# A change to a kernel

A Trainium2 kernel in raw Bass. Each change is traced through the code before it is run; then its result is given, and at the end why.

## The inputs

From the reference program:

~~~python
D_MODEL = 1024
BATCH = 1
SEQ = 1024
DEPTH = 1
CHUNK = 64
HEAD_DIM = 64
HEAD_UNIT = D_MODEL // (4 * HEAD_DIM)
SB_HEADS = HEAD_UNIT
DIFF_HEADS = HEAD_UNIT
CA_HEADS = HEAD_UNIT
SB_WIDTH = SB_HEADS * HEAD_DIM
DIFF_WIDTH = DIFF_HEADS * 2 * HEAD_DIM
CA_WIDTH = CA_HEADS * HEAD_DIM
MIX_WIDTH = SB_WIDTH + DIFF_WIDTH + CA_WIDTH
QKV_WIDTH = 3 * MIX_WIDTH
Q_BLOCK = 128
CA_LEFT_CHUNKS = 8
CA_BAND = (CA_LEFT_CHUNKS + 1) * CHUNK
CA_REL_CLIP = 128
T5_BUCKETS = 32
T5_MAX_DIST = 256
N_GROUPS = 4
EXPERTS_PER_GROUP = 8
N_EXPERTS = N_GROUPS * EXPERTS_PER_GROUP
TOP_K_INNER = 2
D_EXPERT = 512
MOE_BLOCK = 128
EPS = 1e-6
kernel_name = "hybrid_sb_diff_chunk_hmoe"
_drawn_inputs = setup_inputs
def setup_inputs(seed: int = 0) -> dict:
    key = jax.random.key(seed)
    ks = jax.random.split(key, 20)
    f32 = jnp.float32
    def nrm(k, shape, scale):
        return jax.random.normal(k, shape, f32) * scale
    return {
        'x': nrm(ks[0], (BATCH, SEQ, D_MODEL), 1.0),
        't5_bias': nrm(ks[1], (T5_BUCKETS, DIFF_HEADS), 0.1),
        'attn_norm': 1.0 + nrm(ks[2], (DEPTH, D_MODEL), 0.02),
        'w_in': nrm(ks[3], (DEPTH, D_MODEL, QKV_WIDTH), D_MODEL ** -0.5),
        'diff_qk_norm': 1.0 + nrm(ks[4], (DEPTH, 2, HEAD_DIM), 0.02),
        'diff_lambda': nrm(ks[5], (DEPTH, 4, HEAD_DIM), 0.1),
        'diff_subln': 1.0 + nrm(ks[6], (DEPTH, 2 * HEAD_DIM), 0.02),
        'ca_qk_norm': 1.0 + nrm(ks[7], (DEPTH, 2, HEAD_DIM), 0.02),
        'ca_rel_bias': nrm(ks[8], (DEPTH, 2 * CA_REL_CLIP + 1, CA_HEADS), 0.1),
        'w_out': nrm(ks[9], (DEPTH, MIX_WIDTH, D_MODEL), MIX_WIDTH ** -0.5),
        'ffn_norm': 1.0 + nrm(ks[10], (DEPTH, D_MODEL), 0.02),
        'router_group_w': nrm(ks[11], (DEPTH, D_MODEL, N_GROUPS), D_MODEL ** -0.5),
        'router_group_b': nrm(ks[12], (DEPTH, N_GROUPS), 0.01),
        'router_expert_w': nrm(ks[13], (DEPTH, D_MODEL, N_EXPERTS), D_MODEL ** -0.5),
        'router_expert_b': nrm(ks[14], (DEPTH, N_EXPERTS), 0.01),
        'expert_w_gate': nrm(ks[15], (DEPTH, N_EXPERTS, D_MODEL, D_EXPERT), D_MODEL ** -0.5),
        'expert_w_up': nrm(ks[16], (DEPTH, N_EXPERTS, D_MODEL, D_EXPERT), D_MODEL ** -0.5),
        'expert_w_down': nrm(ks[17], (DEPTH, N_EXPERTS, D_EXPERT, D_MODEL), D_EXPERT ** -0.5),
    }
def setup_inputs(seed=0):
    import zlib
    import numpy as np
    out = dict(_drawn_inputs(seed))
    spreads = {}
    factors = {'ca_qk_norm': 8.0,
     'ca_rel_bias': 20.58,
     'router_group_b': 12.213,
     'router_expert_b': 15.423,
     'diff_subln': 3.133,
     'ffn_norm': 3.533}
    for name, (base, spread) in spreads.items():
        noise = np.random.default_rng([zlib.crc32(name.encode()), seed]).standard_normal(out[name].shape)
        drawn = base * np.exp(spread * noise) if base else spread * noise
        out[name] = __import__('jax').numpy.asarray(drawn.astype(out[name].dtype))
    for name, factor in factors.items():
        out[name] = (out[name] * factor).astype(out[name].dtype)
    return out
~~~

## The kernel

This version passes the check below. Parts that the changes do not touch are left out, as marked.

~~~python
import math
from contextlib import ExitStack
import numpy as np
import concourse.bass as bass
from concourse import mybir
ALU = mybir.AluOpType
ACT = mybir.ActivationFunctionType
AX = mybir.AxisListType
F32 = mybir.dt.float32
F32R = mybir.dt.float32r
BF16 = mybir.dt.bfloat16
I32 = mybir.dt.int32
U32 = mybir.dt.uint32
P = 128
BANK = 512
# ... lines 16 to 19 left out
HEAD = 64
# ... lines 21 to 23 left out
BAND = 4
TOP = 2
# ... lines 26 to 43 left out
def hybrid_block(nc, x, t5_bias, attn_norm, w_in, diff_qk_norm, diff_lambda, diff_subln, ca_qk_norm,
                 ca_rel_bias, w_out, ffn_norm, group_w, group_b, expert_w, expert_b, w_gate, w_up, w_down, out):
    _, S, D = x.shape
    QKV = w_in.shape[2]
    NE, _, DE = w_gate.shape[1:]
    NG = group_w.shape[2]
    EG = NE // NG
    T = S // P
    KD = D // P
    KE = DE // P
    CH = QKV // BANK
    NR = NG + NE
    NB = NE + TOP * S // P
    SBW = D // 4
# ... lines 58 to 61 left out
    SB_PAIRS, DF_PAIRS, CA_PAIRS = SBW // P, 2 * SBW // P, SBW // P
# ... lines 63 to 70 left out
    y_rows = nc.dram_tensor("y_rows", [TOP * S, D], F32).ap()
    with ExitStack() as ctx:
        def sb(name, shape, dt=F32):
            return ctx.enter_context(nc.sbuf_tensor(name, shape, dt))
        def sem(name):
            return ctx.enter_context(nc.semaphore(name))
        ARENA = 49152
        arena = sb("arena", [P, ARENA])
# ... lines 79 to 84 stand in the diff
            if dt != F32:
                v = v.bitcast(dt)
            if len(dims) == 1:
                return v
            names = "abcd"[:len(dims)]
            sizes = {c: d for c, d in zip(names[1:], dims[1:])}
            return v.rearrange(f"p ({' '.join(names)}) -> p {' '.join(names)}", **sizes)
        proj = part(0, T, QKV)
        x_all = part(16384, T, D)
        aT_hi = rounded("aT_hi", 24576, KD, S)
        merged = part(24576, T, D)
# ... lines 96 to 103 left out
        lam_in = part(4 * QKV + 3 * BANK + CA_LINE + 1, 4 * HEAD)
        lam_junk = part(4 * QKV + 3 * BANK + CA_LINE + 1 + 4 * HEAD, HEAD)
        lines_in = part(5 * QKV - 304, T5_BUCKETS + 2 * CLIP + 1)[0:NH]
        q_stage, k_stage = part(32768, T, P), part(33792, T, P)
        squares = part(32768, 2, T, P)
        qT_hi, qT_lo = rounded("qT_hi", 34816, S), rounded("qT_lo", 35840, S)
        kT_hi, kT_lo = rounded("kT_hi", 36864, S), rounded("kT_lo", 37888, S)
        df_bias = part(38912, S)
# ... lines 112 to 142 stand in the diff
        subln = sb("subln", [P, 2 * HEAD])
        qk_gain = sb("qk_gain", [P, 4])
        lam_sum = sb("lam_sum", [P, 2])
# ... lines 146 to 192 left out
        blk_end = sb("blk_end", [P, NE])
        blk_start = sb("blk_start", [P, NE])
        rank = sb("rank", [P, TOP, T])
        rank_i = sb("rank_i", [P, TOP, T], I32)
        hi_i = sb("hi_i", [P, TOP, T], I32)
        lo_i = sb("lo_i", [P, TOP, T], I32)
        hi_f = sb("hi_f", [P, TOP, T])
        lo_f = sb("lo_f", [P, TOP, T])
        first_blk = sb("first_blk", [P, TOP, T])
        blk = sb("blk", [P, TOP, T])
        empty = sb("empty", [P, NB])
# ... lines 204 to 210 stand in the diff
        def banks(first, n):
            return psum[:, first:first + n, :].rearrange("p a b -> p (a b)")
        s_const = sem("s_const")
        s_ident = sem("s_ident")
        s_waits_met = sem("s_waits_met")
        s_pool_const = sem("s_pool_const")
        s_lines_in = sem("s_lines_in")
        s_lines = sem("s_lines")
        s_lines_out = sem("s_lines_out")
        s_dve_const = sem("s_dve_const")
        s_lam_sum = sem("s_lam_sum")
        s_lam_exp = sem("s_lam_exp")
        s_lam = sem("s_lam")
        s_x = [sem(f"s_x{i}") for i in range(4)]
        n_sq = sem("n_sq"); n_ms = sem("n_ms"); n_rstd = sem("n_rstd"); n_a = sem("n_a")
        n_tp = sem("n_tp"); n_aT_act = sem("n_aT_act"); n_aT_dve = sem("n_aT_dve")
        n_aT_lo = n_aT_dve
        w_landed = [sem(f"w_landed{i}") for i in range(2)]
        w_hi = sem("w_hi"); w_lo = sem("w_lo"); w_half_used = sem("w_half_used")
        acc_ready = sem("acc_ready"); acc_act = sem("acc_act"); acc_dve = sem("acc_dve")
        def attention_sems(kind):
# ... lines 232 to 236 left out
            used = {"sb": set(names) - {"squared", "qk_ms_ready", "qk_rstd_ready", "bias_landed", "bias_ready",
                                        "summed", "inverse", "mixed", "yd_ready", "yd_ss_ready", "yd_ms_ready",
                                        "yd_rstd_ready", "merged_ready"},
                    "df": set(names) - {"abs_done", "exp_done", "lp_ready", "sp_ready", "sp_masked", "scanned",
                                        "w_exp"},
                    "ca": set(names) - {"abs_done", "exp_done", "lp_ready", "sp_ready", "sp_masked", "scanned",
                                        "w_exp", "mixed", "yd_ready", "yd_ss_ready", "yd_ms_ready",
# ... lines 244 to 250 stand in the diff
        c_fT_act = sem("c_fT_act"); c_fT_dve = sem("c_fT_dve"); c_lg = sem("c_lg"); c_logits = sem("c_logits")
# ... lines 252 to 263 stand in the diff
            def __init__(self, kind, s, q, k, v, o, pairs):
                self.kind, self.s, self.q, self.k, self.v, self.o, self.pairs = kind, s, q, k, v, o, pairs
                self.units = 2 * T
                self.results = T if kind == "df" else 2 * T
            def tile(self, r):
                return r if self.kind == "df" else r // 2
            def keys(self, t):
                first = max(0, t - BAND) if self.kind == "ca" else 0
# ... lines 272 to 279 left out
        DF = Plan("df", DFS, DF_Q, DF_K, DF_V, DF_O, DF_PAIRS)
        CA = Plan("ca", CAS, CA_Q, CA_K, CA_V, CA_O, CA_PAIRS)
        def cols(first, p, width=P, step=P):
            return bass.ds(p * step + first, width)
        def wait_alone(eng, semaphore, value):
            eng.wait_ge(semaphore, value)
            eng.sem_inc(s_waits_met, 1)
        def wait_slot(eng, a, p, r, slots):
            back = r - slots if r >= slots else max(i for i in range(a.results) if i % slots == r % slots)
            g = len(a.groups(back)) - 1
            before, per = a.group_no(g, back)
# ... lines 291 to 293 left out
        def _(sp):
# ... lines 295 to 301 left out
            for h in range(2):
                sp.dma_start(w_in_ring[:, h, :, :], w_in_tiles[h, :, :, 0:BANK]).then_inc(w_landed[h], 16)
            with sp.Fori(1, CH) as c:
                for h in range(2):
# ... lines 306 to 309 left out
                    sp.dma_start(w_in_ring[:, h, :, :], w_in_tiles[h, :, :, bass.ds(c * BANK, BANK)]).then_inc(w_landed[h], 16)
            def bias_loads(a, line, tiles):
                with sp.Fori(0, a.pairs) as p:
                    sp.wait_ge(a.s["z_read"], p * a.units + 2)
                    for m, tile in enumerate(tiles):
                        src = bass.AP(line.tensor, (p * len(tiles) + m) * line.shape[1], [[1, P], [1, tile.shape[1]]])
                        sp.dma_start(tile, src).then_inc(a.s["bias_landed"], 16)
            sp.wait_ge(n_a, T)
            sp.dma_start(attn_gain[:, :], ffn_norm.to_broadcast([P, D])).then_inc(s_gain, 16)
            sp.wait_ge(s_lines_out, 32)
            sp.wait_ge(acc_act, (CH + 1) * T // 2)
# ... lines 321 to 355 stand in the diff
            for i in range(4):
                sp.wait_ge(s_y[i], 48)
# ... lines 358 to 364 left out
        def _(pe):
            for a in (SB, DF, CA):
# ... lines 367 to 374 stand in the diff
                    last = pe.transpose(psum[:, first_bank + k // 4, (k % 4) * P:(k % 4 + 1) * P],
                                        src[:, k * P:(k + 1) * P], ident[:, :])
                return last
            with pe.Fori(0, T // 2) as i:
# ... lines 379 to 383 left out
            def split_product(out, pairs, start, stop):
                n = 0
                for l_hi, l_lo, r_hi, r_lo in pairs:
                    for lhs, rhs in ((l_hi, r_hi), (l_hi, r_lo), (l_lo, r_hi)):
                        last = pe.matmul(out, lhs, rhs, start=start and n == 0,
                                         stop=stop and n == 3 * len(pairs) - 1)
                        n += 1
                return last
            pe.wait_ge(n_aT_act, 2 + T)
            pe.wait_ge(n_aT_lo, 2 + T)
            with pe.Fori(0, CH) as c:
                for h in range(2):
                    pe.wait_ge(w_lo, c * 2 + (h + 1))
                    for t in range(T):
                        if h == 0:
                            pe.wait_ge(acc_act if t % 2 == 0 else acc_dve, c * (T // 2) + (t // 2 + 1))
                        rows = range(h * KD // 2, (h + 1) * KD // 2)
# ... lines 401 to 418 left out
            def logits_of(a, p, u):
                t, m = u // 2, u % 2
                first, n = a.keys(t)
                pe.wait_ge(a.s["z_read"], p * a.units + (u + 1))
                rows = slice(HEAD * m, HEAD * (m + 1))
# ... lines 424 to 430 left out
            def transpose_weights(a, p, r, weights):
                pe.wait_ge(a.s["p_ready"], p * a.results + (r + 1))
                groups = a.groups(r)
                for g, tiles in enumerate(groups):
                    before, per = a.group_no(g, r)
# ... lines 436 to 440 left out
            def result_of(a, p, r):
                first, n = a.keys(a.tile(r))
# ... lines 443 to 446 left out
                for g, tiles in enumerate(groups):
                    before, per = a.group_no(g, r)
# ... lines 449 to 474 left out
            pe.wait_ge(DFS["merged_ready"], DF.pairs * DF.results)
# ... lines 476 to 484 left out
            pe.wait_ge(CAS["o_read"], 2 + CA.pairs * CA.results)
            def merged_tile(i, j):
# ... lines 487 to 502 stand in the diff
                transpose_tile(f_buf[:, j % 2, :], 4).then_inc(c_ftp, 1)
            def router_tile(i, j):
                pe.wait_ge(c_fT_act, i * 2 + (j + 1))
                pe.wait_ge(c_fT_dve, i * 2 + (j + 1))
# ... lines 507 to 513 stand in the diff
            with pe.Fori(0, T // 2 - 1) as i:
                for j in (1, 2):
# ... lines 516 to 534 left out
            pe.wait_ge(r_vals, 1)
# ... lines 536 to 543 left out
            def gather_tp(b):
                pe.wait_ge(xg_landed, b * 16 + 16)
                for k in range(KD):
# ... lines 547 to 589 stand in the diff
            act.sem_inc(n_sq, 1)
            act.sem_inc(c_sq, 1)
            act.sem_inc(acc_act, T // 2)
            for a in (SB, DF, CA):
                act.sem_inc(a.s["pt_sb0"], 1)
            act.sem_inc(SBS["o_read"], 2)
            act.sem_inc(c_mT_act, 1)
            act.sem_inc(y_act, 1)
# ... lines 598 to 652 left out
            def copy_pt0(a, p, r):
                before, per = a.group_no(0, r)
# ... lines 655 to 718 left out
            act.wait_ge(DFS["merged_ready"], DF.pairs * DF.results)
            def ca_pair(p, after):
                high_qk(CA, p, qk_gain[:, 2:3], qk_gain[:, 3:4])
                for s in range(CA.units + 2):
                    if s >= 2:
                        copy_pt0(CA, p, s - 2)
                    if s < CA.units:
# ... lines 726 to 731 stand in the diff
            act.wait_ge(CAS["o_read"], 2 + CA.pairs * CA.results)
# ... lines 733 to 739 stand in the diff
                act.activation(out_junk, h2[:, bass.ds(i * 2 + j, 1), :].rearrange("p a b -> p (a b)"), ACT.Square,
                               accum_out=ss[:, bass.ds(i * 2 + j, 1)]).then_inc(c_sq, 1)
            def store_f(i, j):
                act.wait_ge(c_f, i * 2 + (j + 1))
                act.wait_ge(c_fsaved, i * 32 + 16 * (j + 2))
                act.dma_start(f_rows[bass.ds(i * 2 * P + j * P, P), :], f_buf[:, j % 2, :]).then_inc(c_fsaved, 16)
            def copy_fT(i, j):
                act.wait_ge(c_ftp, i * 2 + (j + 1))
                act.copy(fT[:, 0:4, :], psum[:, 4, :].rearrange("p (a b) -> p a b", a=4)).then_inc(c_fT_act, 1)
# ... lines 749 to 761 left out
            copy_fT(T // 2 - 1, 1)
            act.wait_ge(r_gexp_in, 1)
# ... lines 764 to 798 stand in the diff
            dve.sem_inc(acc_dve, T // 2)
            for a in (SB, DF, CA):
                dve.sem_inc(a.s["pt_sb1"], 1)
                dve.sem_inc(a.s["z_read"], 2)
            for a in (DF, CA):
                dve.sem_inc(a.s["o_read"], 2)
                dve.sem_inc(a.s["qk_ms_ready"], 2)
            dve.sem_inc(c_mT_dve, 1)
            dve.sem_inc(c_h2, 2)
            dve.sem_inc(c_logits, 1)
            dve.sem_inc(y_dve, 1)
            dve.memset(ones[:, :], 1.0)
            dve.memset(mhalf[:, :], -0.5).then_inc(s_dve_const, 1)
            def low_aT(t):
                high = aT_hi[:, :, t * P:(t + 1) * P]
# ... lines 814 to 867 left out
            def copy_pt1(a, p, r):
                if len(a.groups(r)) < 2:
                    return
                before, per = a.group_no(1, r)
# ... lines 872 to 882 left out
            def biased(a, p, u, slot, stat, m, tile):
                t = u // 2
                first, n = a.keys(t)
# ... lines 886 to 892 left out
                dve.wait_ge(a.s["bias_landed"], p * 16 * len(tiles) + 16 * len(tiles))
# ... lines 894 to 974 left out
            dve.wait_ge(DFS["merged_ready"], DF.pairs * DF.results)
            def ca_pair(p, after):
                low_qk(CA, p, qk_gain[:, 2:3], qk_gain[:, 3:4])
                mask_bias(CA, p, ca_bias)
                dve.wait_ge(CAS["bias_ready"], p + 1)
                for s in range(CA.units + 3):
# ... lines 981 to 985 left out
                    if 1 <= s <= CA.units:
                        dve.wait_ge(CAS["p_ready"], p * CA.units + s)
# ... lines 988 to 993 stand in the diff
                        dve.wait_ge(CAS["inverse"], p * CA.results + (r + 1))
                        dve.tensor_scalar(merged[:, r // 2, cols(CA_O + HEAD * (r % 2), p, HEAD)],
                                          psum[:, 6 + r % 2, 0:HEAD], inv[:, r % 4, 0:1], None, ALU.mult) \
                            .then_inc(CAS["o_read"], 1)
            with dve.Fori(0, CA.pairs - 1) as p:
                ca_pair(p, (CA, p + 1))
            ca_pair(CA.pairs - 1, None)
            def row(tensor, i, j):
                return tensor[:, bass.ds(i * 2 + j, 1), :].rearrange("p a b -> p (a b)")
            dve.wait_ge(CAS["o_read"], 2 + CA.pairs * CA.results)
            dve.wait_ge(s_pool_const, 1)
            dve.wait_ge(s_gain, 32)
            dve.wait_ge(s_x_again, 32)
# ... lines 1007 to 1014 stand in the diff
                    dve.wait_ge(c_acc, i * 4 + (2 * j + n + 5))
                    dve.tensor_tensor(half, psum[:, 2 + n, :], half, ALU.add).then_inc(c_h2, 1)
            def copy_fT(i, j):
                dve.wait_ge(c_ftp, i * 2 + (j + 1))
                dve.tensor_copy(fT[:, 4:8, :], psum[:, 5, :].rearrange("p (a b) -> p a b", a=4)).then_inc(c_fT_dve, 1)
# ... lines 1020 to 1027 left out
            def router_logits(i, j):
                dve.wait_ge(c_lg, i * 2 + (j + 1))
                dve.tensor_tensor(row(logits, i, j), psum[:, 6, 0:NR], b_r[:, :], ALU.add).then_inc(c_logits, 1)
# ... lines 1031 to 1048 left out
            def step(ins, told=None):
                if told is not None:
                    ins.then_inc(told, 1)
                    dve.wait_ge(told, 1)
                else:
                    steps[0] += 1
                    ins.then_inc(r_dve, 1)
                    dve.wait_ge(r_dve, steps[0])
            def over(ap, axis, n):
                dims = [list(d) for d in ap.ap]
# ... lines 1059 to 1116 left out
            for c in range(TOP):
                step(dve.tensor_tensor(pos_hot[:, c, :, :], over(iota_f[:, :], 0, T), over(lo_f[:, c, :], 1, P),
                                       ALU.is_equal))
                step(dve.tensor_tensor(blk_hot[:, c, :, :], over(iota_f[:, 0:NB], 0, T), over(blk[:, c, :], 1, NB),
                                       ALU.is_equal))
# ... lines 1122 to 1128 stand in the diff
            dve.wait_ge(r_rows, 1)
            told = psum[:, 2, 0:3 * NB].rearrange("p (a b) -> p a b", a=3)
            step(dve.tensor_scalar(empty[:, :], told[:, 0, :], 0.0, 65536.0, ALU.is_equal, ALU.mult))
            step(dve.scalar_tensor_tensor(empty[:, :], told[:, 0, :], 1.0, empty[:, :], ALU.subtract, ALU.add))
            step(dve.scalar_tensor_tensor(row_f[:, 0, :], told[:, 1, :], float(P), empty[:, :], ALU.mult, ALU.add))
# ... lines 1134 to 1164 stand in the diff
                                         ALU.add).then_inc(f_part, 1)
                dve.wait_ge(f_part, t + 1)
# ... lines 1167 to 1169 left out
        def _(pool):
            pool.sem_inc(c_fsaved, 32)
# ... lines 1172 to 1199 left out
            def stage_plain(a, p, n):
                first, stage = ((a.q, q_stage), (a.k, k_stage))[n]
# ... lines 1202 to 1206 left out
            def stage_normed(a, p, part_no):
                n, h = part_no // 2, part_no % 2
                first, stage = ((a.q, q_stage), (a.k, k_stage))[n]
# ... lines 1210 to 1243 left out
            def df_pair(p, after):
                for s in range(T + 4):
                    if 3 <= s < T + 3:
                        t = s - 3
                        pool.wait_ge(DFS["yd_ms_ready"], p * T + (t + 1))
                        pool.tensor_tensor(yd_rstd[:, t % 2:t % 2 + 1], yd_ms[:, t % 2:t % 2 + 1], mhalf[:, 0:1],
                                           ALU.pow).then_inc(DFS["yd_rstd_ready"], 1)
                    if s == 3:
                        pool.wait_ge(DFS["k_tp"], p + 1)
# ... lines 1253 to 1257 left out
            df_pair(DF.pairs - 1, (CA, 0))
            pool.wait_ge(DFS["merged_ready"], DF.pairs * DF.results)
            with pool.Fori(0, CA.pairs - 1) as p:
                pool.wait_ge(CAS["k_tp"], p + 1)
                root_mean_squares(CA, p + 1)
                for n in range(4):
                    stage_normed(CA, p + 1, n)
# ... lines 1265 to 1278 stand in the diff
                    inverse_root(i, j)
            for j in range(2):
# ... lines 1281 to 1286 left out
            def gather(b):
                pool.tensor_copy(tok_col[:, :], row_i[:, 0, bass.ds(b, 1)]).then_inc(tok_ready, 1)
                wait_alone(pool, tok_ready, b + 1)
                pool.indirect_dma_start(out=xg, out_offset=None, in_=f_rows,
                                        in_offset=bass.IndirectOffsetOnAxis(ap=tok_col[:, 0:1], axis=0),
                                        bounds_check=S - 1, oob_is_err=False).then_inc(xg_landed, 16)
            def scatter(b):
                pool.wait_ge(y_act, b + 2)
                pool.wait_ge(y_dve, b + 2)
# ... lines 1296 to 1300 left out
            last_b = pool.value_load(last_i[0:1, 0:1], min_val=NE - 1, max_val=NB - 2)
# ... lines 1302 to 1331 left out
~~~

## The check

Each version is built for the chip and then run in the instruction-level simulator with its race detector on. The run must end, and the outputs must be finite and agree with the reference within bounds. A version can fail by a data race, a semaphore race, a deadlock, NaN or inf, wrong values, a read of memory that it has not written, or a refusal by the build. The simulator fills memory that was never written with NaN and refuses most reads of bytes that still belong to an earlier tile.

## Change 1, to the kernel above

~~~diff
--- before.py
+++ after.py
@@ -79,6 +79,8 @@
         arena_at = nc.sbuf_base - 4 * ARENA
         def rounded(name, first, *dims):
             return nc.alloc_sbuf_tensor_at(name, [P, *dims], F32R, offset=arena_at + 4 * first)
+        def whole(name, first, *dims):
+            return nc.alloc_sbuf_tensor_at(name, [P, *dims], F32, offset=arena_at + 4 * first)
         def part(first, *dims, dt=F32):
             n = int(np.prod(dims)) * (2 if dt == BF16 else 4) // 4
             v = arena[:, first:first + n]
@@ -112,31 +114,35 @@
         ca_bias = [part(39936, CA_W), part(48128, CA_W)]
         work = part(40960, 6, S)
         pt_sb = part(47104, 2, BANK)
-        w_out_sb = part(0, KD, D)
+        w_out_in = whole("w_out_in", 0, T, QKV)[:, :, 0:D]
+        w_out_r = rounded("w_out_r", 0, T, QKV)
+        w_out_lo, w_out_hi = w_out_r[:, :, 0:D], w_out_r[:, :, D:2 * D]
+        m_stage = [part((6 + i) * QKV + 2 * D, D) for i in range(2)]
+        out_junk = part(5 * QKV + 2 * D, D)
         h2 = part(32768, T, D)
-        m_stage = part(22528, 2, D)
-        mT = part(40960, 2, KD, P)
-        f_buf = part(43008, 2, D)
-        fT = part(45056, KD, P)
-        out_junk = part(46080, D)
-        gu_ring = part(0, 2, KD, 2 * DE)
-        gu_first = part(8192, KD, 2 * DE)
-        dn_ring = part(2 * KD * 2 * DE, 3, KE, D)
+        mT_hi = [rounded(f"mT_hi{i}", 40960 + i * D, KD, P) for i in range(2)]
+        mT_lo = [rounded(f"mT_lo{i}", 43008 + i * D, KD, P) for i in range(2)]
+        f_buf = part(45056, 2, D)
+        fT = part(47104, KD, P)
+        UNITS = 6
+        unit_in = [part(u * 4096, KE, BANK) for u in range(UNITS)]
+        unit_lo_w = [rounded(f"unit_lo_w{u}", u * 4096, KE, BANK) for u in range(UNITS)]
+        unit_hi_w = [rounded(f"unit_hi_w{u}", u * 4096 + 2048, KE, BANK) for u in range(UNITS)]
         xg = part(40960, D)
-        xT = part(41984, KD, P)
-        silu = part(43008, DE)
-        hid = part(43520, DE)
-        hT = part(44032, KE, P)
-        y_sb = part(44544, D)
+        xT_hi, xT_lo = rounded("xT_hi", 41984, KD, P), rounded("xT_lo", 43008, KD, P)
+        hT_hi, hT_lo = rounded("hT_hi", 44032, KE, P), rounded("hT_lo", 44544, KE, P)
+        y_sb = part(45056, D)
+        silu = part(46080, DE)
+        hid = part(46592, DE)
         pos_hot = part(28672, TOP, T, P, dt=BF16)
         blk_hot = part(29696, TOP, T, NB)
         blk_vals = part(30464, TOP, T, 3 * NB, dt=BF16).rearrange("p c t (a b) -> p c t a b", a=3)
         hot = part(31616, TOP, T, NE)
         picked = part(32128, TOP, T, NE)
-        be_cmp = part(45568, NB, NE)[0:1]
-        e_all = part(47104, T, NG, EG)
-        row_f = part(47488, 2, NB)
-        logits = part(47616, T, NR)
+        be_cmp = part(24576, NB, NE)[0:1]
+        e_all = part(48128, T, NG, EG)
+        row_f = part(48384, 2, NB)
+        logits = part(48480, T, NR)
         y_tiles = part(0, T, TOP, D)
         ident = sb("ident", [P, P])
         attn_gain = sb("attn_gain", [P, D])
@@ -204,7 +210,7 @@
         row_i = sb("row_i", [P, 2, NB], I32)
         be_f = sb("be_f", [1, NB])
         be_i = sb("be_i", [1, NB], I32)
-        last_i = sb("last_i", [1, 1], I32)
+        last_i = sb("last_i", [1, 2], I32)
         tok_col = sb("tok_col", [P, 1], I32)
         row_col = sb("row_col", [P, 1], I32)
         psum = ctx.enter_context(nc.psum_tensor("psum", [P, 8, BANK], F32))
@@ -244,7 +250,7 @@
                                         "yd_rstd_ready", "merged_ready"}}[kind]
             return {n: sem(f"{kind}_{n}") for n in names if n in used}
         SBS, DFS, CAS = attention_sems("sb"), attention_sems("df"), attention_sems("ca")
-        s_wout = sem("s_wout"); s_x_again = sem("s_x_again")
+        s_wout = sem("s_wout"); c_w_hi = sem("c_w_hi"); c_w_lo = sem("c_w_lo"); s_x_again = sem("s_x_again")
         c_stage = sem("c_stage"); c_tp = sem("c_tp"); c_mT_act = sem("c_mT_act"); c_mT_dve = sem("c_mT_dve")
         c_acc = sem("c_acc"); c_h2 = sem("c_h2"); c_sq = sem("c_sq"); c_ms = sem("c_ms"); c_rstd = sem("c_rstd")
         c_f = sem("c_f"); c_fsaved = sem("c_fsaved"); c_ftp = sem("c_ftp")
@@ -252,12 +258,14 @@
         r_dve = sem("r_dve"); r_gexp_in = sem("r_gexp_in"); r_gexp = sem("r_gexp"); r_esec_in = sem("r_esec_in")
         r_esec = sem("r_esec"); r_hot = sem("r_hot"); r_counted = sem("r_counted"); r_vals = sem("r_vals")
         r_rows = sem("r_rows"); r_table = sem("r_table"); r_idx = sem("r_idx"); s_gain = sem("s_gain")
-        gate_landed = sem("gate_landed"); up_landed = sem("up_landed"); down_landed = sem("down_landed")
+        unit_landed = [(w_landed[0], CH), (w_landed[1], CH), (DFS["bias_landed"], DF_PAIRS),
+                       (CAS["bias_landed"], 2 * CA_PAIRS), (s_wout, 1), (sem("unit_landed5"), 0)]
+        unit_hi = sem("unit_hi"); unit_lo = sem("unit_lo"); unit_used = sem("unit_used")
         tok_ready = sem("tok_ready"); row_ready = sem("row_ready"); xg_zero = sem("xg_zero"); xg_landed = sem("xg_landed")
         x_tp = sem("x_tp"); xT_act = sem("xT_act"); xT_dve = sem("xT_dve")
-        g_ready = sem("g_ready"); u_ready = sem("u_ready"); silu_ready = sem("silu_ready")
+        silu_ready = sem("silu_ready"); hT_high = sem("hT_high")
         h_ready = sem("h_ready"); h_tp = sem("h_tp"); hT_ready = sem("hT_ready")
-        y_ready = sem("y_ready"); y_act = sem("y_act"); y_dve = sem("y_dve"); y_stored = sem("y_stored")
+        y_act = sem("y_act"); y_dve = sem("y_dve"); y_stored = sem("y_stored")
         s_y = s_x
         f_part = sem("f_part"); f_out = sem("f_out"); out_stored = sem("out_stored")
         class Plan:
@@ -321,35 +329,36 @@
             sp.wait_ge(acc_dve, (CH + 1) * T // 2)
             bias_loads(DF, t5_line, [df_bias])
             bias_loads(CA, ca_line, ca_bias)
+            sp.wait_ge(DFS["merged_ready"], DF.pairs * DF.results)
+            sp.dma_start(w_out_in, w_out[0].rearrange("(k p) n -> p k n", p=P)).then_inc(s_wout, 16)
             sp.wait_ge(CAS["o_read"], 2 + CA.pairs * CA.results)
-            sp.dma_start(w_out_sb, w_out[0].rearrange("(k p) n -> p k n", p=P)).then_inc(s_wout, 16)
             for j in range(2):
                 half = T // 2 * P
                 sp.dma_start(h2[:, j * (T // 2):(j + 1) * (T // 2), :],
                              x_rows[j * half:(j + 1) * half, :].rearrange("(t p) d -> p t d", p=P)).then_inc(s_x_again, 16)
-            sp.dma_start(gu_first[:, :, 0:DE], w_gate[0, 0].rearrange("(k p) n -> p k n", p=P)).then_inc(gate_landed, 16)
-            sp.dma_start(gu_first[:, :, DE:2 * DE], w_up[0, 0].rearrange("(k p) n -> p k n", p=P)).then_inc(up_landed, 16)
-            sp.dma_start(dn_ring[:, 0, :, :], w_down[0, 0].rearrange("(k p) n -> p k n", p=P)).then_inc(down_landed, 16)
+            def load_unit(u, e):
+                if u < 4:
+                    src = (w_gate, w_up)[u // 2][0, e, :, :].rearrange("(h k p) n -> h p k n", p=P, h=2)[u % 2]
+                else:
+                    src = w_down[0, e, :, :].rearrange("(k p) n -> p k n", p=P)[:, :, (u - 4) * BANK:(u - 3) * BANK]
+                sp.dma_start(unit_in[u], src).then_inc(unit_landed[u][0], 16)
+            sp.wait_ge(c_acc, 4 + 2 * T)
+            for u in range(4):
+                load_unit(u, 0)
             sp.wait_ge(r_idx, 1)
-            sp.wait_ge(c_acc, 4 + 2 * T)
             last_b = sp.value_load(last_i[0:1, 0:1], min_val=NE - 1, max_val=NB - 2)
             with sp.Fori(1, last_b + 1) as b:
-                e = sp.value_load(be_i[0:1, bass.ds(b, 1)], min_val=0, max_val=NE - 1)
-                slot = (b + 1) % 2
-                sp.wait_ge(xg_landed, b * 16 + 16)
-                wait_alone(sp, u_ready, b)
-                sp.wait_ge(gate_landed, b * 16)
-                sp.dma_start(gu_ring[:, slot, :, 0:DE], w_gate[0, e, :, :].rearrange("(k p) n -> p k n", p=P)) \
-                    .then_inc(gate_landed, 16)
-                sp.wait_ge(up_landed, b * 16)
-                sp.dma_start(gu_ring[:, slot, :, DE:2 * DE], w_up[0, e, :, :].rearrange("(k p) n -> p k n", p=P)) \
-                    .then_inc(up_landed, 16)
-                sp.wait_ge(y_ready, b * 2)
-                sp.wait_ge(down_landed, b * 16)
-                sp.dma_start(dn_ring[:, b % 3, :, :], w_down[0, e, :, :].rearrange("(k p) n -> p k n", p=P)) \
-                    .then_inc(down_landed, 16)
-            sp.wait_ge(y_stored, last_b * 16 + 16)
-            sp.wait_ge(y_ready, last_b * 2 + 6)
+                for u in range(UNITS):
+                    if u in (0, 4):
+                        e = sp.value_load(be_i[0:1, bass.ds(b if u == 0 else b - 1, 1)], min_val=0, max_val=NE - 1)
+                    wait_alone(sp, unit_used, b * UNITS + (u + 1 - UNITS))
+                    load_unit(u, e)
+            e = sp.value_load(be_i[0:1, bass.ds(last_b, 1)], min_val=0, max_val=NE - 1)
+            for u in (4, 5):
+                wait_alone(sp, unit_used, last_b * UNITS + (u + 1))
+                load_unit(u, e)
+            wait_alone(sp, y_stored, last_b * 16 + 16)
+            sp.wait_ge(unit_used, last_b * UNITS + (UNITS + 2))
             y_t = y_rows.rearrange("(t c p) d -> p t c d", p=P, c=TOP)
             for i in range(4):
                 sp.dma_start(y_tiles[:, i, :, :], y_t[:, i, :, :]).then_inc(s_y[i], 16)
@@ -367,8 +376,6 @@
                 for g in range(2):
                     pe.sem_inc(a.s[f"pt{g}"], a.group_no(g, 0)[1])
             pe.sem_inc(c_acc, 4)
-            pe.sem_inc(u_ready, 1)
-            pe.sem_inc(y_ready, 4)
             pe.wait_ge(s_ident, 2)
             def transpose_tile(src, first_bank):
                 for k in range(KD):
@@ -487,16 +494,16 @@
                 pe.wait_ge(c_stage, i * 2 + (j + 1))
                 pe.wait_ge(c_mT_act, i * 2 + (j + 1))
                 pe.wait_ge(c_mT_dve, i * 2 + (j + 1))
-                transpose_tile(m_stage[:, j % 2, :], 0).then_inc(c_tp, 1)
+                transpose_tile(m_stage[j % 2], 0).then_inc(c_tp, 1)
             def out_tile(i, j):
                 pe.wait_ge(c_mT_act, i * 2 + (j + 2))
                 pe.wait_ge(c_mT_dve, i * 2 + (j + 2))
                 for n in range(2):
                     pe.wait_ge(c_h2, i * 4 + (2 * j + n + 1))
-                    for k in range(KD):
-                        last = pe.matmul(psum[:, 2 + n, :], mT[:, j % 2, k, :], w_out_sb[:, k, n * BANK:(n + 1) * BANK],
-                                         start=(k == 0), stop=(k == KD - 1))
-                    last.then_inc(c_acc, 1)
+                    cs = slice(n * BANK, (n + 1) * BANK)
+                    split_product(psum[:, 2 + n, :], [(mT_hi[j % 2][:, k, :], mT_lo[j % 2][:, k, :], w_out_hi[:, k, cs],
+                                                       w_out_lo[:, k, cs]) for k in range(KD)],
+                                  start=True, stop=True).then_inc(c_acc, 1)
             def f_tile(i, j):
                 pe.wait_ge(c_f, i * 2 + (j + 1))
                 pe.wait_ge(c_logits, i * 2 + (j + 1))
@@ -507,7 +514,7 @@
                 for k in range(KD):
                     last = pe.matmul(psum[:, 6, 0:NR], fT[:, k, :], w_r[:, k, :], start=(k == 0), stop=(k == KD - 1))
                 last.then_inc(c_lg, 1)
-            pe.wait_ge(s_wout, 16)
+            pe.wait_ge(c_w_lo, KD)
             merged_tile(0, 0)
             merged_tile(0, 1)
             out_tile(0, 0)
@@ -547,43 +554,40 @@
                     last = pe.transpose(psum[:, 4 + k // 4, (k % 4) * P:(k % 4 + 1) * P], xg[:, k * P:(k + 1) * P],
                                         ident[:, :])
                 last.then_inc(x_tp, 1)
-            def gate_up(b, slot):
+            def unit_product(u, i, bank, high, low_part, start, stop):
+                pe.wait_ge(unit_lo, i + 1)
+                split_product(psum[:, bank, :], [(high[:, k, :], low_part[:, k, :], unit_hi_w[u][:, k, :], unit_lo_w[u][:, k, :])
+                                                 for k in range(KE)], start=start, stop=stop).then_inc(unit_used, 1)
+            def gate_up(b):
                 pe.wait_ge(xT_act, b + 1)
                 pe.wait_ge(xT_dve, b + 1)
-                for part_no, landed, ready in ((0, gate_landed, g_ready), (1, up_landed, u_ready)):
-                    pe.wait_ge(landed, b * 16 + 16)
-                    for k in range(KD):
-                        last = pe.matmul(psum[:, part_no, :], xT[:, k, :],
-                                         gu_ring[:, slot, k, part_no * DE:(part_no + 1) * DE],
-                                         start=(k == 0), stop=(k == KD - 1))
-                    last.then_inc(ready, 1)
+                for u in range(4):
+                    rows = slice(u % 2 * KE, (u % 2 + 1) * KE)
+                    unit_product(u, b * UNITS + u, u // 2, xT_hi[:, rows, :], xT_lo[:, rows, :], u % 2 == 0, u % 2 == 1)
             def hidden_tp(b):
                 pe.wait_ge(h_ready, b + 1)
                 for k in range(KE):
                     last = pe.transpose(psum[:, 6, k * P:(k + 1) * P], hid[:, k * P:(k + 1) * P], ident[:, :])
                 last.then_inc(h_tp, 1)
-            def down(b, slot):
+            def down(b, i):
                 pe.wait_ge(hT_ready, b + 1)
-                pe.wait_ge(down_landed, b * 16 + 16)
                 pe.wait_ge(y_act, b + 1)
                 pe.wait_ge(y_dve, b + 1)
                 for n in range(2):
-                    for k in range(KE):
-                        last = pe.matmul(psum[:, 2 + n, :], hT[:, k, :], dn_ring[:, slot, k, n * BANK:(n + 1) * BANK],
-                                         start=(k == 0), stop=(k == KE - 1))
-                    last.then_inc(y_ready, 1)
+                    unit_product(4 + n, i + n, 2 + n, hT_hi[:, :, :], hT_lo[:, :, :], True, True)
             pe.wait_ge(r_idx, 1)
             last_b = pe.value_load(last_i[0:1, 0:1], min_val=NE - 1, max_val=NB - 2)
             gather_tp(0)
-            gate_up(0, 1)
+            gate_up(0)
+            pe.sem_inc(unit_used, 2)
             gather_tp(1)
             with pe.Fori(1, last_b + 1) as b:
                 hidden_tp(b - 1)
-                gate_up(b, (b + 1) % 2)
+                gate_up(b)
                 gather_tp(b + 1)
-                down(b - 1, (b + 2) % 3)
+                down(b - 1, b * UNITS + 4)
             hidden_tp(last_b)
-            down(last_b, last_b % 3)
+            down(last_b, last_b * UNITS + UNITS)
         @block.scalar
         def _(act):
             act.sem_inc(n_aT_act, 2)
@@ -726,6 +730,9 @@
                         exp_rows(CA, p, s, s % 4, s % 4, 0)
                     if s == 4 and after:
                         squares_of(*after)
+                    if 4 <= s < 4 + KD and not after:
+                        act.wait_ge(s_wout, 16)
+                        act.copy(w_out_hi[:, s - 4, :], w_out_in[:, s - 4, :]).then_inc(c_w_hi, 1)
             with act.Fori(0, CA.pairs - 1) as p:
                 ca_pair(p, (CA, p + 1))
             ca_pair(CA.pairs - 1, None)
@@ -733,7 +740,7 @@
             def copy_mT(i, j):
                 act.wait_ge(c_tp, i * 2 + (j + 1))
                 act.wait_ge(c_acc, i * 4 + (2 * j + 2))
-                act.copy(mT[:, j % 2, 0:4, :], psum[:, 0, :].rearrange("p (a b) -> p a b", a=4)).then_inc(c_mT_act, 1)
+                act.copy(mT_hi[j % 2][:, :, :], banks(0, 2).rearrange("p (a b) -> p a b", a=KD)).then_inc(c_mT_act, 1)
             def square_sum(i, j):
                 act.wait_ge(c_h2, i * 4 + (2 * j + 4))
                 act.wait_ge(c_sq, i * 2 + (j + 1))
@@ -764,35 +771,59 @@
             act.activation(g_exp[:, :, :], g_exp[:, :, :], ACT.Exp).then_inc(r_gexp, 1)
             act.wait_ge(r_esec_in, 1)
             act.activation(e_sec[:, :], e_gap[:, :], ACT.Exp).then_inc(r_esec, 1)
+            def high_unit(u, times):
+                landed, before = unit_landed[u]
+                act.wait_ge(landed, times * 16 + before * 16)
+                act.copy(unit_hi_w[u][:, :, :], unit_in[u]).then_inc(unit_hi, 1)
             def copy_xT(b):
                 act.wait_ge(x_tp, b + 1)
-                act.copy(xT[:, 0:4, :], psum[:, 4, :].rearrange("p (a b) -> p a b", a=4)).then_inc(xT_act, 1)
+                act.copy(xT_hi[:, :, :], banks(4, 2).rearrange("p (a b) -> p a b", a=KD)).then_inc(xT_act, 1)
             def silu_of(b):
-                act.wait_ge(g_ready, b + 1)
+                act.wait_ge(unit_used, b * UNITS + 2)
                 act.activation(silu, psum[:, 0, :], ACT.Silu).then_inc(silu_ready, 1)
             def copy_hT(b):
                 act.wait_ge(h_tp, b + 1)
-                act.copy(hT, psum[:, 6, :].rearrange("p (a b) -> p a b", a=KE)).then_inc(hT_ready, 1)
-            def copy_y(b, first=False):
-                act.wait_ge(y_ready, b * 2 + 5)
+                act.copy(hT_hi[:, :, :], psum[:, 6, :].rearrange("p (a b) -> p a b", a=KE)).then_inc(hT_high, 1)
+            def copy_y(b, i, first=False):
+                act.wait_ge(unit_used, i + 1)
                 if not first:
                     act.wait_ge(y_stored, b * 16)
                 act.copy(y_sb[:, 0:BANK], psum[:, 2, :]).then_inc(y_act, 1)
+            def pass_of(b, first=False, final=False):
+                copy_hT(b)
+                high_unit(4, b + 1)
+                high_unit(5, b + 1)
+                silu_of(b + 1)
+                if not final:
+                    high_unit(0, b + 3)
+                    high_unit(1, b + 3)
+                copy_xT(b + 2)
+                if not final:
+                    high_unit(2, b + 3)
+                copy_y(b, b * UNITS + (UNITS + 4), first)
+                if not final:
+                    high_unit(3, b + 3)
+            for u in range(4):
+                high_unit(u, 1)
+            act.sem_inc(unit_hi, 2)
             act.wait_ge(r_idx, 1)
             last_b = act.value_load(last_i[0:1, 0:1], min_val=NE - 1, max_val=NB - 2)
+            before_last = act.value_load(last_i[0:1, 1:2], min_val=NE - 2, max_val=NB - 3)
             copy_xT(0)
             silu_of(0)
+            high_unit(0, 2)
+            high_unit(1, 2)
             copy_xT(1)
-            def block_of(b, first=False):
-                copy_hT(b)
-                silu_of(b + 1)
-                copy_xT(b + 2)
-                copy_y(b, first)
-            block_of(0, first=True)
-            with act.Fori(1, last_b) as b:
-                block_of(b)
+            high_unit(2, 2)
+            high_unit(3, 2)
+            pass_of(0, first=True)
+            with act.Fori(1, before_last) as b:
+                pass_of(b)
+            pass_of(before_last, final=True)
             copy_hT(last_b)
-            copy_y(last_b)
+            for u in (4, 5):
+                high_unit(u, last_b + 1)
+            copy_y(last_b, last_b * UNITS + UNITS)
         @block.vector
         def _(dve):
             dve.sem_inc(n_aT_dve, 2)
@@ -988,6 +1019,11 @@
                         dve.reciprocal(inv[:, (s - 1) % 4, 0:1], total[:, (s - 1) % 4, 0:1]).then_inc(CAS["inverse"], 1)
                     if s == 5 and after:
                         mean_squares(*after)
+                    if 5 <= s < 5 + KD and not after:
+                        k = s - 5
+                        dve.wait_ge(c_w_hi, k + 1)
+                        dve.tensor_tensor(w_out_lo[:, k, :], w_out_in[:, k, :], w_out_hi[:, k, :].bitcast(F32),
+                                          ALU.subtract).then_inc(c_w_lo, 1)
                     if s >= 3:
                         r = s - 3
                         dve.wait_ge(CAS["o_ready"], p * CA.results + (r + 1))
@@ -1007,8 +1043,9 @@
             def copy_mT(i, j):
                 dve.wait_ge(c_tp, i * 2 + (j + 1))
                 dve.wait_ge(c_acc, i * 4 + (2 * j + 2))
-                dve.tensor_copy(mT[:, j % 2, 4:8, :], psum[:, 1, :].rearrange("p (a b) -> p a b", a=4)) \
-                    .then_inc(c_mT_dve, 1)
+                dve.wait_ge(c_mT_act, i * 2 + (j + 2))
+                dve.tensor_tensor(mT_lo[j % 2][:, :, :], banks(0, 2).rearrange("p (a b) -> p a b", a=KD),
+                                  mT_hi[j % 2][:, :, :].bitcast(F32), ALU.subtract).then_inc(c_mT_dve, 1)
             def residual(i, j):
                 for n in range(2):
                     half = h2[:, bass.ds(i * 2 + j, 1), n * BANK:(n + 1) * BANK].rearrange("p a b -> p (a b)")
@@ -1122,7 +1159,9 @@
                 step(dve.tensor_scalar(blk_vals[:, c, :, 0, :], blk_hot[:, c, :, :], part_id[:, 0:1], None, ALU.mult))
                 step(dve.tensor_tensor(blk_vals[:, c, :, 1, :], blk_hot[:, c, :, :], over(tile_id[:, :], 1, NB), ALU.mult))
                 step(dve.tensor_scalar(blk_vals[:, c, :, 2, :], blk_hot[:, c, :, :], float(c), None, ALU.mult))
-            step(dve.tensor_scalar(last_i[0:1, 0:1], blk_end[0:1, NE - 1:NE], 1.0, None, ALU.subtract), r_vals)
+            for n in range(2):
+                last = dve.tensor_scalar(last_i[0:1, n:n + 1], blk_end[0:1, NE - 1:NE], float(n + 1), None, ALU.subtract)
+            step(last, r_vals)
             step(dve.tensor_tensor(be_cmp[:, :, :], over(blk_end[0:1, :], 0, NB), over(iota_f[0:1, 0:NB], 1, NE), ALU.is_le))
             step(dve.tensor_reduce(be_f[:, :], be_cmp[:, :, :], AX.X, ALU.add))
             step(dve.tensor_scalar(be_i[:, :], be_f[:, :], float(NE - 1), None, ALU.min), r_idx)
@@ -1134,31 +1173,63 @@
             step(dve.scalar_tensor_tensor(row_f[:, 1, :], told[:, 1, :], float(P), row_f[:, 0, :], ALU.mult, ALU.add))
             step(dve.scalar_tensor_tensor(row_f[:, 1, :], told[:, 2, :], float(P), row_f[:, 1, :], ALU.mult, ALU.add))
             step(dve.tensor_copy(row_i[:, :, :], row_f[:, :, :]), r_table)
-            def copy_xT(b):
-                dve.wait_ge(x_tp, b + 1)
-                dve.tensor_copy(xT[:, 4:8, :], psum[:, 5, :].rearrange("p (a b) -> p a b", a=4)).then_inc(xT_dve, 1)
+            def low_unit(u, i):
+                dve.wait_ge(unit_hi, i + 1)
+                dve.tensor_tensor(unit_lo_w[u][:, :, :], unit_in[u], unit_hi_w[u][:, :, :].bitcast(F32), ALU.subtract) \
+                    .then_inc(unit_lo, 1)
+            def low_xT(b):
+                dve.wait_ge(xT_act, b + 1)
+                dve.tensor_tensor(xT_lo[:, :, :], banks(4, 2).rearrange("p (a b) -> p a b", a=KD),
+                                  xT_hi[:, :, :].bitcast(F32), ALU.subtract).then_inc(xT_dve, 1)
+            def low_hT(b):
+                dve.wait_ge(hT_high, b + 1)
+                dve.tensor_tensor(hT_lo[:, :, :], psum[:, 6, :].rearrange("p (a b) -> p a b", a=KE),
+                                  hT_hi[:, :, :].bitcast(F32), ALU.subtract).then_inc(hT_ready, 1)
             def hidden(b):
-                dve.wait_ge(u_ready, b + 2)
+                dve.wait_ge(unit_used, b * UNITS + 4)
                 dve.wait_ge(silu_ready, b + 1)
                 dve.tensor_tensor(hid, silu, psum[:, 1, :], ALU.mult).then_inc(h_ready, 1)
-            def copy_y(b, first=False):
-                dve.wait_ge(y_ready, b * 2 + 6)
+            def copy_y(b, i, first=False):
+                dve.wait_ge(unit_used, i + 1)
                 if not first:
                     dve.wait_ge(y_stored, b * 16)
                 dve.tensor_copy(y_sb[:, BANK:2 * BANK], psum[:, 3, :]).then_inc(y_dve, 1)
+            def pass_of(b, first=False, final=False):
+                low_hT(b)
+                low_unit(4, b * UNITS + (UNITS + 4))
+                low_unit(5, b * UNITS + (UNITS + 5))
+                if not final:
+                    low_unit(0, b * UNITS + 2 * UNITS)
+                hidden(b + 1)
+                if not final:
+                    low_unit(1, b * UNITS + (2 * UNITS + 1))
+                low_xT(b + 2)
+                if not final:
+                    low_unit(2, b * UNITS + (2 * UNITS + 2))
+                copy_y(b, b * UNITS + (UNITS + 5), first)
+                if not final:
+                    low_unit(3, b * UNITS + (2 * UNITS + 3))
+            for u in range(4):
+                low_unit(u, u)
+            dve.sem_inc(unit_lo, 2)
             dve.wait_ge(r_idx, 1)
             last_b = dve.value_load(last_i[0:1, 0:1], min_val=NE - 1, max_val=NB - 2)
-            copy_xT(0)
+            before_last = dve.value_load(last_i[0:1, 1:2], min_val=NE - 2, max_val=NB - 3)
+            low_xT(0)
+            low_unit(0, UNITS)
             hidden(0)
-            copy_xT(1)
-            def block_of(b, first=False):
-                hidden(b + 1)
-                copy_xT(b + 2)
-                copy_y(b, first)
-            block_of(0, first=True)
-            with dve.Fori(1, last_b) as b:
-                block_of(b)
-            copy_y(last_b)
+            low_unit(1, UNITS + 1)
+            low_xT(1)
+            low_unit(2, UNITS + 2)
+            low_unit(3, UNITS + 3)
+            pass_of(0, first=True)
+            with dve.Fori(1, before_last) as b:
+                pass_of(b)
+            pass_of(before_last, final=True)
+            low_hT(last_b)
+            for n in range(2):
+                low_unit(4 + n, last_b * UNITS + (UNITS + n))
+            copy_y(last_b, last_b * UNITS + (UNITS + 1))
             for t in range(T):
                 dve.wait_ge(s_y[t % 4], 16 * (t // 4 + 3))
                 dve.scalar_tensor_tensor(h2[:, t, :], y_tiles[:, t, 0, :], gates[:, t, 0:1], h2[:, t, :], ALU.mult,
@@ -1265,14 +1336,14 @@
             pool.wait_ge(CAS["o_read"], 2 + CA.pairs * CA.results)
             def stage_merged(i, j):
                 pool.wait_ge(c_tp, i * 2 + (j - 1))
-                pool.tensor_copy(m_stage[:, j % 2, :], merged[:, bass.ds(i * 2 + j, 1), :].rearrange("p a b -> p (a b)")) \
+                pool.tensor_copy(m_stage[j % 2], merged[:, bass.ds(i * 2 + j, 1), :].rearrange("p a b -> p (a b)")) \
                     .then_inc(c_stage, 1)
             def inverse_root(i, j):
                 pool.wait_ge(c_ms, i * 2 + (j + 1))
                 pool.tensor_tensor(rstd[:, bass.ds(i * 2 + j, 1)], ms[:, bass.ds(i * 2 + j, 1)], mhalf[:, 0:1],
                                    ALU.pow).then_inc(c_rstd, 1)
             for j in range(2):
-                pool.tensor_copy(m_stage[:, j, :], merged[:, j, :]).then_inc(c_stage, 1)
+                pool.tensor_copy(m_stage[j], merged[:, j, :]).then_inc(c_stage, 1)
             with pool.Fori(0, T // 2 - 1) as i:
                 for j in range(2):
                     stage_merged(i, j + 2)
~~~

### Trace

1. Hunks in order.
 - `whole` is added.
 - The arena is re-laid: `w_out_in/lo/hi` inside the old `proj` rows, `m_stage`, `out_junk`, `mT_hi/lo`, `f_buf`, `fT`, six weight units, `xT/hT` halves, `y_sb`, `silu`, `hid`, `be_cmp`, `e_all`, `row_f`, `logits`.
 - `last_i` grows to 2 columns.
 - Semaphores `c_w_hi`, `c_w_lo`, `unit_hi/lo/used`, `hT_high`, one `unit_landed` are added; gate/up/down/g/u/y ones go.
 - SP loads `w_out` early and streams units.
 - PE uses `split_product` in banks 0 to 3.
 - ACT makes high parts, DVE low parts.
 - Pool stages through the new `m_stage`.

2. Addresses, with T=KD=8, KE=4, QKV=3072, D=1024. `mT_hi` is 40960 to 43008, `mT_lo` to 45056, `f_buf` to 47104, `fT` to 48128, `e_all` to 48384, `row_f` to 48480, `logits` to 48768, below 49152. Units cover 0 to 24576 and `be_cmp` 24576 to 26112, below `pos_hot` at 28672. Nothing live at the same time overlaps in this list.

3. Does the early `w_out` load hit live `proj` data? It writes columns 0:1024 of all rows after `sp.wait_ge(DFS["merged_ready"], ...)`, and ACT writes 1024:2048 in the last CA pair. The column constants of CA are left out. Widths 768, 1536 and 768 in that order would put CA at 2304; the order itself is unseen. `m_stage` and `out_junk` use columns from 2048 only after `o_read`.

4. Split of `w_out`: ACT at s=4..11 (of 18) writes rows 0..7 after `s_wout` 16. DVE at s=5..12 (of 19) waits `c_w_hi` k+1 and subtracts in place. PE waits `c_w_lo` 8. SP issues the load after the bias load of pair 1, which needs only pair 0's `z_read`, so ACT's wait at s=4 does not close a cycle.

5. `mT`: tile n waits `c_acc` 2n+2, and tile n-2 has brought it to 4+2(n-1)=2n+2. DVE waits `c_mT_act` n+2, reached by tile n from the initial 1. So ACT and DVE read banks 0 and 1 in turn, and PE refills after both. The placing of `copy_mT` relative to `residual` on DVE is left out; the new wait on ACT is not shown to cycle.

6. Reused landing semaphores: `w_landed` ends at 6 loads = CH; DF bias at 4 = `DF_PAIRS`; CA bias at 2 tiles × 2 pairs = 4; `s_wout` at 1. `times * 16 + before * 16` matches each. A reload of a unit follows `unit_used`, hence the previous landing, so two loads of one unit are never in flight together.

7. First overwrites by the units. Loads 0..3 wait `c_acc` 20 = 4+2·8, the end of every `w_out` read. Units 4 and 5 cover `out_junk` (17408) and `m_stage` (20480, 23552); their first loads wait `unit_used` 5 and 6, which presuppose PE's passage through `gate_up(0)`, behind the routing. `xT`, `hT`, `y_sb` and `silu` are first written after the routing or behind the gather of stored `f_rows`.

8. Index arithmetic in `unit_hi` and `unit_lo`, if increments arrive in program order. Four copies plus 2 make 6. Block 1's gates make 7..10, and `low_unit(0, UNITS)` waits 7. `pass_of(0)` makes 11 and 12 for units 4, 5; DVE waits 11 and 12; then 13..16 for block 2. At the end, units 4 and 5 have index 6·last_b+6 and +7 on ACT, DVE and PE. The non-final guards skip exactly the gates of block last_b+1.

9. `unit_used` likewise: round b is 6b+1..6b+4 for gates, 6b+5 and 6b+6 for `down(b-1)`, and the last `down` gives 6·last_b+8, which SP awaits. `copy_y(0)` waits 11 on ACT and 12 on DVE, matching `down(0, 10)`. SP's reload of unit 0 in round 1 waits 1, in round 2 waits 7.

10. Does the steady state cycle? ACT in pass 0 takes hT(0), units 4, 5, silu(1), units 0, 1, xT(2), unit 2, y(0), unit 3. PE reaches `gate_up(1)` from the units made before the pass, then `gather_tp(2)`, then `down(0)` on units 4, 5. SP's round 2 waits 7..10 from `gate_up(1)`. DVE takes hT, the units, xT and y in the same order behind ACT, with `hidden(1)` between units 0 and 1. No cycle appears in the printed lines.

11. WAR and banks. `xT_hi` for b+2 is written after `x_tp` of a transpose behind `gate_up(b+1)`; the skill's TensorE page has matmuls complete in program order. `hT` is overwritten after `hidden_tp(b)`, behind `down(b-1)`. Bank 0 is rewritten after `xT_act`, behind `silu_of`; bank 1 after `xT_dve`, behind `hidden`. ACT and DVE read banks 4, 5 and then 6 in turn. These close.

12. The fillers that step 8 and 9 took as ordered: can they arrive early? PE has `gate_up(0)` followed by `pe.sem_inc(unit_used, 2)` with no wait between. ACT has four `high_unit(u, 1)` and then `act.sem_inc(unit_hi, 2)`; DVE has four `low_unit(u, u)` and then `dve.sem_inc(unit_lo, 2)`. The skill's PSUM page states that a sequencer-only semaphore op waits only for earlier instructions to be dispatched, so its increment can fire while an earlier engine instruction is in flight.

13. Follow ACT's. Once their loads have landed, the copies can stand together in the engine queue, 8 deep by the skill's advanced-details page, and four fit. The bare +2 may take `unit_hi` to 2 with no copy finished. DVE's `dve.wait_ge(unit_hi, i + 1)` with i=0 waits 1, which either `high_unit(0)` or the filler can meet. With the filler first, `low_unit(0)` reads `unit_hi_w[0]` before ACT wrote this weight.

14. The same for PE: `silu_of(0)` waits `unit_used` 2, and SP's first reload of unit 0 waits 1. The bare +2 meets both while the gate products may be running, so bank 0 could be read mid-group. For DVE, the bare +2 can take `unit_lo` to 2 with no low part written.

15. Do the older bare increments have this shape? Those printed, such as `act.sem_inc(acc_act, T // 2)`, stand at the head of a stream, before any producer of that semaphore. `s_waits_met` is only raised in the printed lines, never awaited. So only the three new fillers sit behind unfinished producers on the same counter. No printed line orders them, and no drain precedes them.

16. Weighing: counts, addresses and the steady pipeline close. The fillers on `unit_hi` and `unit_used` leave early waits that two different increments can meet; `unit_hi` is met first, and any data race follows from it. If the checker takes a bare increment as retiring in engine order, the version would pass, which keeps the forecast uncertain. The forecast is a semaphore race.

Verdict before the run: it fails with a semaphore race (chance of passing: 42 in 100).

### Result

The version failed with a semaphore race.

~~~text
SemaphoreRace: DVE (I-5552) waits for semaphore $232 unit_hi >= 1, which can be met by Activation (I-3735) (incremented it to 1) and also by Activation (I-3742) (incremented it to 6): on hardware the wait may pass after either.
~~~

## Trying a fix

Steps 12 and 13 found it: I-5552 is `low_unit(0, 0)`, I-3735 the first copy and I-3742 the filler on `unit_hi`. Steps 14 and 15 name the same slip on `unit_lo` and `unit_used`. Let each filler follow its four counted increments, so a wait for 4 precedes it.

~~~diff
--- before.py
+++ after.py
@@ -580,4 +580,5 @@
             gather_tp(0)
             gate_up(0)
+            pe.wait_ge(unit_used, 4)
             pe.sem_inc(unit_used, 2)
             gather_tp(1)
@@ -806,4 +807,5 @@
             for u in range(4):
                 high_unit(u, 1)
+            act.wait_ge(unit_hi, 4)
             act.sem_inc(unit_hi, 2)
             act.wait_ge(r_idx, 1)
@@ -1212,4 +1214,5 @@
             for u in range(4):
                 low_unit(u, u)
+            dve.wait_ge(unit_lo, 4)
             dve.sem_inc(unit_lo, 2)
             dve.wait_ge(r_idx, 1)
~~~

Each engine awaits its own four increments, so the filler is ordered after what the waits for 1 to 4 count. The totals stay 6. None of the four producers needs the filler: the copies need landings, the low parts need copies, and `gate_up(0)` needs those and block 0's `xT`. No deadlock is added. The risk is a second fault the early stop hid, in the aliased arena or the left-out lines. Chance of passing: 77 in 100.

The patched version passed the check.

The run confirms that the simulator accepts all three counters and shows no second fault behind the first; the patched version was not run on a chip. The patch cures the fault. It also orders more than the counters: PE now lets the products of `gate_up(0)` finish before it issues `gather_tp(1)`. No run tested the `unit_used` and `unit_lo` waits alone, so no run shows that either is needed; those fillers too stood behind unfinished producers of their semaphores.

## Why change 1 failed

The deciding rule is the Trainium skill's PSUM page: a sequencer-only semaphore op waits only for earlier instructions to be dispatched, not completed. An increment that a wait did not count is safe if it is ordered after that wait or after the increments it counted; the filler was ordered after neither. Before the change, `pe.sem_inc(u_ready, 1)` and `pe.sem_inc(y_ready, 4)` stood at the head of PE's stream, ahead of every producer.

A chip could be harmed: DVE could subtract an unwritten `unit_hi_w[0]`, leaving a wrong `unit_lo_w[0]`. How often that would occur was not run.

The trace in hindsight. The forecast was right. Steps 12 and 13 decided it and hold. Step 8 computed its counts only "if increments arrive in program order", and step 12 reopened that condition.

Step 14's two further fillers, on `unit_used` and `unit_lo`, were not reported by the failing run; the patched version guards both with a wait for 4.

Steps 3, 5 and 15 leaned on left-out lines: the CA column order, the placing of DVE's `copy_mT`, and the unprinted uses of `s_waits_met`. The patched version's pass settles the simulator's view of the address, count and deadlock doubts, not the chip's.

To carry over. When a change puts a bare semaphore increment behind instructions that raise the same semaphore on completion, check each wait that the increment could meet: the increment is safe there if it is ordered after that wait or after the increments which the wait counted. A wait for their full count in front of the increment, as in the patch, is one way to get the second order. With neither order, the filler can meet a wait meant for an unfinished producer.
